# A change to a kernel

A Trainium2 kernel in raw Bass. Each change is traced through the code before it is run; then its result is given, and at the end why.

## The inputs

From the reference program:

~~~python
D_MODEL = 1024
BATCH = 1
SEQ = 512
DEPTH = 2
CTX_LEN = 256
GRID_W = 64
N_MIXERS = 2
N_HEADS = 8
HEAD_DIM = 64
V_DIM = 2 * HEAD_DIM
QK_WIDTH = N_HEADS * 2 * HEAD_DIM
V_WIDTH = N_HEADS * V_DIM
ROPE_THETA = 10000.0
ROPE_PAIRS = HEAD_DIM // 4
N_FOURIER_GROUPS = 4
FOURIER_GROUP = D_MODEL // N_FOURIER_GROUPS
D_FF = 2816
N_MOD = 9
Q_BLOCK = 128
EPS = 1e-6
N_ATTN_LAYERS = (DEPTH + N_MIXERS - 1) // N_MIXERS
N_FOURIER_LAYERS = DEPTH // N_MIXERS
DEPTH_2 = 1
NSA_HEADS = 8
NSA_KV_HEADS = 2
NSA_GROUP = NSA_HEADS // NSA_KV_HEADS
SWA_HEADS = 8
SWA_KV_HEADS = 2
SWA_GROUP = SWA_HEADS // SWA_KV_HEADS
NSA_WIDTH = NSA_HEADS * HEAD_DIM
SWA_WIDTH = SWA_HEADS * HEAD_DIM
NSA_KV_WIDTH = NSA_KV_HEADS * HEAD_DIM
SWA_KV_WIDTH = SWA_KV_HEADS * HEAD_DIM
CMP_LEN = 32
CMP_STRIDE = 16
CMP_HIDDEN = 256
SLC_LEN = 64
SLC_TOPK = 8
NSA_WINDOW = 256
SLC_QUERY_CHUNK = 64
SWA_WINDOW = 128
BAND_BLOCK = 128
N_GROUPS = 4
EXPERTS_PER_GROUP = 8
EXPERT_TOPK = 2
EXPERT_FF = 256
def setup_inputs(seed=0):
    out = dict(first_inputs(seed))
    for name, value in second_inputs(seed + 1).items():
        if name != "x":
            out[name + "_2"] = value
    return out
def setup_inputs(seed=0):
    import zlib
    import numpy as np
    out = dict(_drawn_inputs(seed))
    spreads = {}
    factors = {'attn_q_g': 4.855,
     'attn_k_g': 4.042,
     'attn_lam_q1': 3.201,
     'attn_lam_k1': 3.914,
     'attn_lam_q2': 3.43,
     'attn_lam_k2': 5.482,
     'norm_mix_g_2': 4.053,
     'cmp_pos_k_2': 6.729,
     'b_group_2': 27.456,
     'b_expert_2': 20.81,
     'norm_final_g_2': 8.048,
     'cmp_pos_v_2': 5.382,
     'sinks_2': 8.0,
     'norm_ffn_g_2': 5.878}
    for name, (base, spread) in spreads.items():
        noise = np.random.default_rng([zlib.crc32(name.encode()), seed]).standard_normal(out[name].shape)
        drawn = base * np.exp(spread * noise) if base else spread * noise
        out[name] = jnp.asarray(drawn.astype(out[name].dtype))
    for name, factor in factors.items():
        out[name] = (out[name] * factor).astype(out[name].dtype)
    return out
~~~

## The kernel

This version passes the check below. Parts that the changes do not touch are left out, as marked.

~~~python
from contextlib import ExitStack
import numpy as np
import concourse.bass as bass
from concourse import mybir
F32 = mybir.dt.float32
F32R = mybir.dt.float32r
ALU = mybir.AluOpType
ACT = mybir.ActivationFunctionType
AX_X = mybir.AxisListType.X
ds = bass.ds
P = 128
D = 1024
KD = D // P
NX = 512
NY = 256
NT = NX + NY
# ... lines 17 to 20 left out
CMP_LEN, CMP_STRIDE, CMP_HIDDEN = 32, 16, 256
CMP_BLOCKS = NX // CMP_STRIDE - CMP_LEN // CMP_STRIDE + 1
# ... lines 23 to 30 left out
HEADS = 8
HD = 64
KT = NT // P
# ... lines 34 to 39 left out
        self.sem = ctx.enter_context(nc.semaphore(name))
# ... lines 41 to 64 left out
def build(nc, io, ctx):
# ... lines 66 to 72 left out
    xy = sb("xy", [P, KD, NT])
    xy_at = nc.sbuf_base - KD * NT * 4
# ... lines 75 to 81 left out
    tmp = sb("tmp", [P, 2, NT])
    rstd = tmp[:, 1, :]
    bones = sb("bones", [P, P])
    ident = sb("ident", [P, P])
# ... lines 86 to 109 left out
    def placed(name, at, shape, dtype=F32):
        return nc.alloc_sbuf_tensor_at(name, shape, dtype, offset=area + at)[:]
# ... lines 112 to 128 left out
    def stage_buffers(tag, which=("big", "work"), own=None):
# ... lines 130 to 136 left out
        hbuf = sb("hbuf" + tag, [P, KD * NT], own)
        h = hbuf[:].rearrange("p (k n) -> p k n", k=KD)
        work = sb("work" + tag, [P, 12 * NT], own)
# ... lines 140 to 148 left out
    turn_done = [count(f"turned{s}") for s in range(1)]
# ... lines 150 to 192 left out
    fm = {n: count(("mixer_" if n[:3] == "wo_" else "first_") + n) for n in ("scaled", "in_high", "in_low", "w_high",
        "w_low", "product", "evacuated", "head_summed", "head_swapped", "rows_rooted", "rows_ready", "head_turned",
        "head_cos", "head_ready", "head_step", "tables_ready", "v_high", "v_low", "v_product",
        "v_evacuated", "lambda_exp", "scores", "top", "exp", "differences", "turned",
# ... lines 197 to 223 left out
    def keep_busy(pe, n, bank=4):
        for _ in range(n):
            pe.matmul(ps[:, bank, 0:P], ident[:], ident[:], start=True, stop=True)
    def spread_roots(pe, cols):
        keep_busy(pe, 3)
        pe.wait_ge(nm["rooted"].sem, nm["rooted"].at + 2)
        for j in range(cols // P):
            mm = pe.matmul(ps[:, 6 + j // 4, j % 4 * P:(j % 4 + 1) * P], inverse[:, 1, j:j + 1].to_broadcast([P, P]), ident[:],
# ... lines 232 to 315 left out
    def start(nxt):
# ... lines 317 to 322 left out
        sm = {n: count("start_" + n) for n in ("x", "product", "line", "turned", "mods")}
        xs = xy[:]
        with nc.Block() as block:
            @block.sync
            def _(sync):
                sync.dma_start(cond[:], io["cond_columns"]).then_inc(loaded.sem, 16)
                sync.dma_start(xs, io["xy"]).then_inc(sm["x"].sem, 16)
                for c, n in enumerate(parts):
# ... lines 331 to 333 left out
                    if c == 0:
                        for dst, name in ((chosen[:], "condition_rows"), (ident[:], "ident")):
# ... lines 336 to 343 left out
            def _(pe):
# ... lines 345 to 354 left out
                def turn(c):
# ... lines 356 to 359 left out
                    mm.then_inc(sm["turned"].sem, 1)
# ... lines 361 to 366 left out
                sum_squares(pe, NT, KD)
                product(2)
                spread_roots(pe, NT)
# ... lines 370 to 375 left out
            def _(vector):
# ... lines 377 to 379 left out
                clear_squares(vector, NT)
                for k in range(KD - 1):
                    add_square(vector, k, NT)
                vector.wait_ge(small_landed.sem, 32)
                vector.wait_ge(sm["turned"].sem, 1)
                last = MOD_BEFORE[0] - 1
                vector.tensor_tensor(mods[0][:, last, :], ps[:, 0, 0:2], bmod[:, last, :], ALU.add).then_inc(sm["mods"].sem, 1)
                for c in range(1, len(parts)):
                    if c == 2:
                        invert_roots(vector, NT)
                    vector.wait_ge(sm["turned"].sem, c + 1)
# ... lines 391 to 401 left out
            def _(scalar):
# ... lines 403 to 406 left out
                for k in range(KD):
                    square_tile(scalar, k, xs[:, k, :], NT)
                for c in range(len(parts)):
                    if c == 2:
                        token_roots(scalar, NT)
# ... lines 412 to 422 left out
    def split_ahead(eng, phases, split, item, before=None, early=False, pause=None):
# ... lines 424 to 449 left out
    def feed_forward(name, i, cols, gain, shift, gate, nxt, mod=None, rooted=False, table=None):
# ... lines 451 to 464 left out
        for c, tiles in enumerate(cuts):
            phases.append(("gate_up", tiles // 2, n, first // 2, tiles, io[name + "_gu"], first, (0, SLOT)))
            n += tiles // 2
            phases.append(("down", dturns, n, c * dturns, tiles, io[name + "_d"], 0, (first * P, (first + tiles) * P)))
            n += dturns
            first += tiles
# ... lines 471 to 500 left out
        with nc.Block() as block:
            @block.sync
            def _(sync):
                def load_slab(ph, t, s):
                    kind, turns, n1, turn0, tiles, w, slab0, (left, right) = ph
# ... lines 506 to 546 left out
            def _(pe):
# ... lines 548 to 557 left out
                def slab(ph, t, s, first):
                    kind, turns, n1, turn0, tiles = ph[:5]
# ... lines 560 to 565 left out
                    def hidden_ready(f):
                        if f in (0, tiles - 2, tiles - 1):
                            b = 1 if f == tiles - 1 else 0
# ... lines 569 to 593 left out
                    else:
                        pe.wait_ge(added[s].sem, t * ns + (r0[s] + turn0 * ns))
                        for c, (a, n) in enumerate(streams):
                            mm = three(down(s, c), lambda w, f: w[:, s, f * P:(f + 1) * P],
                                       lambda f: (a_high[:, f, a:a + n], a_low[:, f, a:a + n]), tiles,
# ... lines 599 to 719 left out
                                                        spread_row(c), ALU.mult, ALU.mult).then_inc(scaled.sem, 1)
                        if k > 0:
                            done = c * KD + k
                            vector.wait_ge(scaled.sem, z0 + done)
                            vector.wait_ge(in_high.sem, h0 + done)
                            vector.scalar_tensor_tensor(h_low[:, k - 1, a:a + n], full[:, k - 1, a:a + n],
                                                        shift[:, k - 1, c:c + 1], h_high[:, k - 1, a:a + n].bitcast(F32),
                                                        ALU.add, ALU.subtract).then_inc(in_low.sem, 1)
                vector.wait_ge(in_low.sem, j0 + KD * ns)
                split_ahead(vector, phases, split, item, before, True, None if mod is None else last_mods)
                for s in range(2):
                    vector.wait_ge(added[s].sem, r0[s] + len(cuts) * dturns * ns)
        if not rooted:
            normed(ns)
        if table is not None:
            tables.at += 16
        split_early()
        squares_taken()
        if mod is not None:
            small_landed.at += 48
            silu_done.at += 1
        for c in norm_names:
            c.at += KD * ns
        for s in range(2):
            ring.n[s] += slabs_of_slot
            high_done[s].at += slabs_of_slot
            slab_done[s].at += slabs_of_slot
            added[s].at += len(cuts) * dturns * ns
            for cs, n in ((silu_g, ns), (act_done, ns), (hidden_high, 1), (hidden_low, 1)):
                cs[s].at += KF // 2 * n
        own.close()
    def rows_of(i):
        return xy[:, :, i * P:(i + 1) * P]
    def own_rows(c):
        return bones[:, c * HD:c * HD + 1].to_broadcast([P, NX])
    def advance(counts, n):
        for c in counts:
            c.at += n
    def first_mixer(nxt):
        gain, shift, gate = mod_gain[0][:, 1], chunk(0, 3), chunk(0, 5)
        QT, T1 = NX // P, KD * P
        HB = 2 * HEADS
        K1 = 1024
        V = placed("V", 0, [P, KT, D])
        full = placed("first_h", 0, [P, KD, NT])
        rope = placed("rope_tables", 24 * K1, [P, 4, NX])
        Q = placed("Q", 32 * K1, [P, HEADS, NX])
        K = placed("K", 48 * K1, [P, HEADS, NT])
        h_high, h_low = placed("first_h_high", 72 * K1, [P, KD, NT], F32R), placed("first_h_low", 96 * K1, [P, KD, NT], F32R)
        sq = placed("head_squares", 136 * K1, [P, 2, NT])
        rows_k = placed("key_roots", 142 * K1, [P, NT])
        lamv = placed("lambdas", 142 * K1, [P, 4, HD])
        sines = placed("sine_tables", 28 * K1, [P, 2, NX])
        SWAP = [(n + 16) % 32 for n in range(32)]
        rows_q, part = tmp[:, 0, 0:NX], tmp[:, 1, 0:NX]
        homes = {"R": ring_at + 2 * SLOT * 4, "A": area + 120 * K1, "B": area + 128 * K1,
                 "X": area + 48 * K1, "Y": area + 56 * K1, "Z": area + 64 * K1}
        split = {}
        for name, at in homes.items():
            split[name] = [nc.alloc_sbuf_tensor_at(f"head_w_{part_}_{name}", [P, T1], F32R, offset=at + 4 * T1 * n)[:]
                           for n, part_ in enumerate(("high", "low"))]
        home_of = "RABXYZABRABRABRA"
        v_high = [nc.alloc_sbuf_tensor_at("value_w_high0", [P, KD, 2 * P], F32R, offset=homes["R"])[:],
                  nc.alloc_sbuf_tensor_at("value_w_high1", [P, KD, 2 * P], F32R, offset=homes["A"])[:]]
# ... lines 784 to 789 stand in the diff
        o_high, o_low = placed("out_high", 0, [P, HEADS, NX], F32R), placed("out_low", 16 * K1, [P, HEADS, NX], F32R)
        wo_high = [placed("out_w_high0", 112 * K1, [P, SLOT], F32R), placed("out_w_high1", 48 * K1, [P, SLOT], F32R)]
        wo_low = [placed("out_w_low0", 132 * K1, [P, SLOT], F32R), placed("out_w_low1", 56 * K1, [P, SLOT], F32R)]
        raw_tables = placed("raw_rope", 136 * K1, [P, 2, NX])
        swapped_gain = placed("swapped_gain", 140 * K1, [P, 2])
        n0 = list(ring.n)
        t0 = tables.at
        sums = slice(HD // 4 - 2, HD // 4)
        UNITS = 4 * KT
        BK = {4 + 2 * hd: hd for hd in range(HEADS)}
        def window(hd):
            return pick[:, HB - 2 - 2 * hd:2 * HB - 2 - 2 * hd]
        def spread(pe, bank, n, hd, rows):
            for c in range(2):
                mm = pe.matmul(ps[c * HD:(c + 1) * HD, bank, 0:n], ident[0:HB, 2 * hd + c:2 * hd + c + 1].to_broadcast([HB, HD]),
                               rows, start=True, stop=True)
            return mm
        def last_use(i):
            return max([j for j in range(i) if home_of[j] == home_of[i]], default=None)
        def w_low(eng, i):
            s = i // 2 % 2
            eng.wait_ge(fm["w_high"].sem, i + 1)
            high, low = split[home_of[i]]
            if i == 3:
                eng.wait_ge(fm["w_low"].sem, 3)
            eng.tensor_tensor(low, ring.buf[:, s, i % 2 * T1:(i % 2 + 1) * T1], high.bitcast(F32), ALU.subtract)\
                .then_inc(fm["w_low"].sem, 1)
        def evacuated_before_key(t):
            return (6, 8)[t] if t < 2 else 7 + t
        with nc.Block() as block:
            @block.sync
            def _(sync):
                for dst, name in ((bones[:], "bones"), (lamv[:], "lam"), (qkg[:], "qk_gain"),
                                  (subg[:, 0:1], "sub_gain"), (raw_tables, "rope"), (swapped_gain, "qk_gain_swapped")):
                    sync.dma_start(dst, io[name]).then_inc(tables.sem, 16)
                for i in range(2, 14):
                    s = i % 2
                    src = io["w_qk"][i] if i < 8 else io["w_v"][i - 8] if i < 12 else io["w_o"][i - 12]
                    if i < 10:
                        sync.wait_ge(fm["w_low"].sem, 2 * i - 2)
                    else:
                        sync.wait_ge(fm["v_low"].sem, i - 9)
                    sync.dma_start(ring.buf[:, s, :], src).then_inc(ring.landed[s], 16)
            @block.tensor
            def _(pe):
                sum_squares(pe, NT)
                spread_roots(pe, NT)
                keep_busy(pe, 9)
                def weights(i):
                    pe.wait_ge(fm["w_low"].sem, i + 1)
                    if i % 2:
                        pe.sem_inc(ring.used[i // 2 % 2], 1)
                def three(out, i, k, a, n, stop):
                    wh, wl = (w[:, k * P:(k + 1) * P] for w in split[home_of[i]])
                    pe.matmul(out, wh, h_high[:, k, a:a + n], start=(k == 0), stop=False)
                    pe.matmul(out, wh, h_low[:, k, a:a + n], start=False, stop=False)
                    return pe.matmul(out, wl, h_high[:, k, a:a + n], start=False, stop=stop)
                def square_sums(i):
                    pe.wait_ge(fm["evacuated"].sem, i + 1)
                    hd = i % HEADS
                    first, last = hd == 0, hd == HEADS - 1
                    if i < HEADS:
                        mm = pe.matmul(ps[0:HB, 6, :], window(hd), sq[:, i % 2, 0:NX], start=first, stop=last)
                    else:
                        pe.matmul(ps[0:HB, 4, :], window(hd), sq[:, i % 2, 0:NX], start=first, stop=last)
                        mm = pe.matmul(ps[0:HB, 5, 0:NY], window(hd), sq[:, i % 2, NX:NT], start=first, stop=last)
                    mm.then_inc(fm["head_summed"].sem, 1)
                def turn_head(i):
# ... lines 858 to 863 left out
                    if which:
                        mm = spread(pe, 5, NY, hd, rows[0:HB, NX:NT])
# ... lines 866 to 923 left out
            def _(scalar):
# ... lines 925 to 931 left out
                def evacuate(i):
                    scalar.wait_ge(fm["product"].sem, i + 1)
                    if i >= 2:
                        scalar.wait_ge(fm["head_summed"].sem, i - 1)
                    if i < HEADS:
                        scalar.activation(Q[:, i, :], ps[:, i % 4, :], ACT.Copy)
                        scalar.activation(sq[:, i % 2, 0:NX], ps[:, i % 4, :], ACT.Square).then_inc(fm["evacuated"].sem, 1)
                        return
                    t = i - HEADS
                    for c, (a, n) in enumerate(STREAMS):
                        scalar.activation(K[:, t, a:a + n], ps[:, 2 * (t % 2) + c, 0:n], ACT.Copy)
                        mm = scalar.activation(sq[:, i % 2, a:a + n], ps[:, 2 * (t % 2) + c, 0:n], ACT.Square)
                    mm.then_inc(fm["evacuated"].sem, 1)
# ... lines 945 to 953 left out
                token_roots(scalar, NT)
# ... lines 955 to 966 left out
                evacuate(0)
                evacuate(1)
# ... lines 969 to 972 left out
                for i in range(2, 5):
                    evacuate(i)
                w_high(8)
                for i in range(5, 7):
                    evacuate(i)
                w_high(9)
                evacuate(7)
                w_high(10)
                evacuate(8)
# ... lines 982 to 985 left out
                for i in range(9, 13):
                    evacuate(i)
                    w_high(i + 3)
                evacuate(13)
                evacuate(14)
                v_split(0)
                evacuate(15)
# ... lines 993 to 1017 left out
            def _(vector):
# ... lines 1019 to 1049 left out
                def finish_head(i):
# ... lines 1051 to 1057 left out
                    if which:
                        hstep_(vector.scalar_tensor_tensor(K[:, hd, NX:NT], K[:, hd, NX:NT], qkg[:, 1:2], ps[:, 5, 0:NY],
# ... lines 1060 to 1068 left out
                invert_roots(vector, NT)
# ... lines 1070 to 1078 left out
                for j in range(2):
                    hstep_(vector.tensor_scalar(rope[:, j, :], raw_tables[:, 0, :], qkg[:, j:j + 1], None, ALU.mult))
                    hstep_(vector.tensor_scalar(sines[:, j, :], raw_tables[:, 1, :], swapped_gain[:, j:j + 1], None, ALU.mult))
                    hstep_(vector.tensor_copy(pick[:, HB - 2 + j:HB - 1 + j], bones[:, j * HD:j * HD + 1]))
                    hstep_(vector.reduce_sum(lamt[:, j:j + 1], lamv[:, 2 * j, :], AX_X))
                hdone()
                vector.sem_inc(fm["tables_ready"].sem, 1)
                stream(1, {})
                for i in range(6, 11):
                    w_low(vector, i)
                vector.wait_ge(fm["rows_rooted"].sem, 1)
                vector.reciprocal(rows_q[0:HB], rows_q[0:HB]).then_inc(fm["rows_ready"].sem, 1)
                for t in range(5):
                    w_low(vector, 11 + t)
                    finish_head(t)
                finish_head(5)
                v_split(0)
                finish_head(6)
                v_split(1)
                finish_head(7)
                vector.wait_ge(fm["rows_rooted"].sem, 3)
                vector.reciprocal(rows_k[0:HB, :], rows_k[0:HB, :]).then_inc(fm["rows_ready"].sem, 1)
                for hd in range(HEADS):
                    finish_head(HEADS + hd)
                    if hd in (0, 3):
                        v_split(2 + hd // 3)
                vector.wait_ge(fm["lambda_exp"].sem, 1)
                hstep_(vector.tensor_tensor(lamt[:, 4:5], lamt[:, 3:4], lamt[:, 2:3], ALU.subtract))
                hdone()
                hstep_(vector.tensor_scalar(lamt[:, 5:6], lamt[:, 4:5], -LAMBDA_INIT, None, ALU.add))
                hdone()
                vector.wait_ge(fm["head_ready"].sem, 2 * HEADS)
        normed(2)
        tables.at += 16 * 6
        for s in range(2):
            ring.n[s] += 6
        tiles = HEADS * QT
        sc = ps[:, 0:4, :].rearrange("p (c b) n -> p c (b n)", c=2)
        tp = ps[:, 4:6, :].rearrange("p b n -> p (b n)")
        n1 = list(ring.n)
        with nc.Block() as block:
            @block.sync
            def _(sync):
                for i in range(2, 4):
                    s = i % 2
                    sync.wait_ge(ring.used[s], n1[s] + 1)
                    sync.dma_start(ring.buf[:, s, :], io["w_o"][i]).then_inc(ring.landed[s], 16)
                prefetch(sync, nxt, [n + 2 for n in n1])
            @block.tensor
            def _(pe):
                def scores(u):
                    hd, q = u // QT, u % QT
                    if u > 0:
                        pe.wait_ge(fm["top"].sem, 2 * u)
                    for a, n in STREAMS:
                        for c in range(2):
                            rows = slice(c * HD, (c + 1) * HD)
                            mm = pe.matmul(sc[:, c, a:a + n], Q[rows, hd, q * P:(q + 1) * P], K[rows, hd, a:a + n],
                                           start=True, stop=True)
                            if a > 0:
                                mm.then_inc(fm["scores"].sem, 1)
                def turn(u):
                    pe.wait_ge(fm["differences"].sem, u + 1)
# ... lines 1142 to 1148 stand in the diff
                        pe.wait_ge(fm["turned_copied"].sem, (hd + 1) * QT)
                        if hd > 0:
                            pe.wait_ge(fm["out_copied"].sem, hd)
                    for m in (2 * part, 2 * part + 1):
                        mm = pe.matmul(ps[:, 6, :], V[:, m, hd * P:(hd + 1) * P], aT[hd % 2][:, m, :],
                                       start=(m == 0), stop=(m == KT - 1))
                    if part == 2:
                        mm.then_inc(fm["values_done"].sem, 1)
                def out_sums(hd):
                    pe.wait_ge(fm["out_squared"].sem, hd + 1)
                    pe.matmul(ps[0:HEADS, 7, :], pick_one(hd), sqo[:, hd % 2, :], start=(hd == 0), stop=False)\
                        .then_inc(fm["out_summed"].sem, 1)
# ... lines 1161 to 1173 stand in the diff
                for hd in (HEADS - 2, HEADS - 1):
                    out_sums(hd)
                for q in range(QT):
                    mm = pe.matmul(ps[0:HEADS, 7, q * P:(q + 1) * P], total[:, 2, q:HEADS * QT:QT], ident[:],
                                   start=False, stop=(q == QT - 1))
                mm.then_inc(fm["out_summed"].sem, 1)
                pe.wait_ge(fm["out_root"].sem, 2)
                for j in range(HEADS):
                    if j >= 3:
                        pe.wait_ge(fm["out_normed"].sem, j - 2)
                    pe.matmul(ps[:, j % 3, :], ident[0:HEADS, j:j + 1].to_broadcast([HEADS, P]), rstd[0:HEADS, 0:NX],
                              start=True, stop=True).then_inc(fm["out_spread"].sem, 1)
                def three(m, k):
                    s = m // 2
                    at = slice((m % 2 * KD + k) * P, (m % 2 * KD + k + 1) * P)
                    out = ps[:, 3 + m % 4, :]
                    pe.matmul(out, wo_high[s % 2][:, at], o_high[:, k, :], start=(k == 0), stop=False)
                    pe.matmul(out, wo_high[s % 2][:, at], o_low[:, k, :], start=False, stop=False)
                    mm = pe.matmul(out, wo_low[s % 2][:, at], o_high[:, k, :], start=False, stop=(k == KD - 1))
                    if k == KD - 1:
                        mm.then_inc(fm["wo_product"].sem, 1)
                for s in range(4):
                    pe.wait_ge(fm["wo_low"].sem, s + 1)
                    pe.sem_inc(ring.used[s % 2], 1)
                    if s == 0:
                        for k in range(KD):
                            pe.wait_ge(fm["out_low"].sem, k + 1)
                            for m in range(2):
                                three(m, k)
                        continue
                    for m in (2 * s, 2 * s + 1):
                        if m >= 4:
                            pe.wait_ge(fm["wo_added"].sem, m - 3)
                        for k in range(KD):
                            three(m, k)
                pe.wait_ge(fm["wo_added"].sem, 6)
                keep_busy(pe, 9)
            @block.scalar
            def _(scalar):
                def evacuate(u):
                    hd, q = u // QT, u % QT
                    scalar.wait_ge(fm["turned"].sem, u + 1)
                    if q == 0 and hd > 1:
                        scalar.wait_ge(fm["values_done"].sem, hd - 1)
                    scalar.activation(aT[hd % 2][:, :, q * P:(q + 1) * P], tp[:, 0:NT].rearrange("p (m n) -> p m n", m=KT),
                                      ACT.Copy).then_inc(fm["turned_copied"].sem, 1)
                def square(hd):
                    scalar.wait_ge(fm["out_copied"].sem, hd + 1)
                    if hd >= 2:
                        scalar.wait_ge(fm["out_summed"].sem, hd - 1)
                    scalar.activation(sqo[:, hd % 2, :], O[:, hd, :], ACT.Square).then_inc(fm["out_squared"].sem, 1)
                def wo_split(s):
                    scalar.wait_ge(ring.landed[s % 2], 16 * (n1[s % 2] + s // 2 + 1))
                    if s >= 2:
# ... lines 1228 to 1243 stand in the diff
                square(HEADS - 1)
                scalar.activation(warm[:, 0:1], eps[:], ACT.Sqrt)
                scalar.wait_ge(fm["out_summed"].sem, HEADS + 1)
                scalar.activation(tmp[0:HEADS, 0, 0:NX], ps[0:HEADS, 7, :], ACT.Sqrt, scale=1.0 / P)\
                    .then_inc(fm["out_root"].sem, 1)
                for j in range(HEADS):
                    scalar.wait_ge(fm["out_normed"].sem, j + 1)
                    scalar.activation(o_high[:, j, :], O[:, j, :], ACT.Copy).then_inc(fm["out_high"].sem, 1)
                for s in (2, 3):
                    wo_split(s)
                for m in range(KD):
                    if m == KD - 1:
                        scalar.activation(warm[:, 0:1], eps[:], ACT.Sqrt)
                    scalar.wait_ge(fm["wo_added"].sem, m + 1)
                    square_tile(scalar, m, xy[:, m, 0:NX], NX)
            @block.vector
            def _(vector):
                def output(hd):
                    vector.wait_ge(fm["values_done"].sem, hd + 1)
                    vector.tensor_copy(O[:, hd, :], ps[:, 6, :]).then_inc(fm["out_copied"].sem, 1)
                def wo_split(s):
                    vector.wait_ge(fm["wo_high"].sem, s + 1)
                    vector.tensor_tensor(wo_low[s % 2], ring.buf[:, s % 2, :], wo_high[s % 2].bitcast(F32), ALU.subtract)\
                        .then_inc(fm["wo_low"].sem, 1)
                def residual(m):
                    vector.wait_ge(fm["wo_product"].sem, m + 1)
                    vector.scalar_tensor_tensor(xy[:, m, 0:NX], ps[:, 3 + m % 4, :], gate[:, m, 0:1], xy[:, m, 0:NX],
                                                ALU.mult, ALU.add).then_inc(fm["wo_added"].sem, 1)
                vector.memset(column[:], 0.0).then_inc(fm["column"].sem, 1)
                vector.wait_ge(fm["column"].sem, 1)
                vector.memset(column[:, HEADS - 1:HEADS], 1.0).then_inc(fm["column"].sem, 1)
                def negated(u):
                    for c in range(2):
# ... lines 1277 to 1283 stand in the diff
                negated(0)
# ... lines 1285 to 1292 stand in the diff
                    vector.wait_ge(fm["column_step"].sem, 2 * u + 1)
# ... lines 1294 to 1301 stand in the diff
                vector.scalar_tensor_tensor(total[:, 2, :], total[:, 0, :], EPS * P, total[:, 0, :], ALU.mult, ALU.mult)\
                    .then_inc(fm["column"].sem, 1)
                vector.wait_ge(fm["column"].sem, 3)
                output(HEADS - 1)
                wo_split(1)
                vector.wait_ge(fm["out_root"].sem, 1)
                vector.reciprocal(rstd[0:HEADS, 0:NX], tmp[0:HEADS, 0, 0:NX]).then_inc(fm["out_root"].sem, 1)
                for j in range(HEADS + 1):
                    if j < HEADS:
                        vector.wait_ge(fm["out_spread"].sem, j + 1)
                        vector.scalar_tensor_tensor(O[:, j, :], O[:, j, :], subg[:, 1:2], ps[:, j % 3, :], ALU.mult, ALU.mult)\
                            .then_inc(fm["out_normed"].sem, 1)
                    if j > 0:
                        vector.wait_ge(fm["out_high"].sem, j)
                        vector.tensor_tensor(o_low[:, j - 1, :], O[:, j - 1, :], o_high[:, j - 1, :].bitcast(F32),
                                             ALU.subtract).then_inc(fm["out_low"].sem, 1)
                clear_squares(vector, NX)
                residual(0)
                residual(1)
                for s in (2, 3):
                    wo_split(s)
                    residual(2 * s - 2)
                    residual(2 * s - 1)
                for m in range(4):
                    add_square(vector, m, NX)
                for m in (4, 5):
                    add_square(vector, m, NX)
                residual(6)
                add_square(vector, 6, NX)
                residual(7)
                vector.wait_ge(fm["wo_added"].sem, KD)
        squares_taken()
        for s in range(2):
            ring.n[s] += 2
        for name, n in (("wo_high", 4), ("wo_low", 4), ("wo_product", KD), ("wo_added", KD)):
            fm[name].at += n
    feature_table = ring.buf[:, 2, 0:D]
    def fourier_mixer(nxt):
        gain, shift, gate = mod_gain[1][:, 1], chunk(1, 3), chunk(1, 5)
        groups, TT, K1 = 4, NX // P, 1024
        C = 2 * (D // groups)
        units = groups * TT
        Y_high, Y_low = (placed(f"fourier_{p}", at * K1, [P, groups, TT, C], F32R) for p, at in (("high", 0), ("low", 32)))
        full = placed("fourier_input", 48 * K1, [P, KD, NX])
        cd_high, cd_low = (placed(f"dft_feature_{p}", at * K1, [P, 2, C], F32R) for p, at in (("high", 64), ("low", 68)))
        cn = placed("dft_token", 88 * K1, [P, 2 * TT, NX])
        cn_high, cn_low = (placed(f"dft_token_{p}", at * K1, [P, 2 * TT, NX], F32R) for p, at in (("high", 72), ("low", 88)))
        h_high, h_low = (placed(f"fourier_h_{p}", at * K1, [P, KD, NX], F32R) for p, at in (("high", 104), ("low", 120)))
        F_high, F_low = (placed(f"fourier_out_{p}", at * K1, [P, KD, NX], F32R) for p, at in (("high", 104), ("low", 120)))
        w_high = [nc.alloc_sbuf_tensor_at("fourier_w_high0", [P, SLOT], F32R, offset=ring_at + 2 * SLOT * 4)[:]] + \
            [placed(f"fourier_w_high{n}", 16 * (n - 1) * K1, [P, SLOT], F32R) for n in (1, 2, 3)]
        w_low = [placed("fourier_w_low0", 64 * K1, [P, SLOT], F32R)] + \
            [placed(f"fourier_w_low{n}", (16 * n - 8) * K1, [P, SLOT], F32R) for n in (1, 2, 3)]
        names = (scaled, in_high, in_low, nm["early_high"], nm["early_low"], proj_done[0], raw_done[0], raw_done[1],
                 fm["wo_high"], fm["wo_low"], fm["wo_product"], fm["wo_added"])
        z0, g0, j0, e0, l0, p0, a0, b0, h0, k0, o0, r0 = (c.at for c in names)
        t0, n0 = tables.at, list(ring.n)
        product, high, low = proj_done[0], raw_done[0], raw_done[1]
        with nc.Block() as block:
            @block.sync
            def _(sync):
                sync.dma_start(gains2[:], io["gains2"]).then_inc(tables.sem, 16)
                sync.dma_start(cn, io["dft_token"].rearrange("p c t n -> p (c t) n")).then_inc(tables.sem, 16)
# ... lines 1365 to 1423 left out
            def _(scalar):
# ... lines 1425 to 1428 left out
                def evacuate(i):
                    scalar.wait_ge(product.sem, p0 + i + 1)
                    bank = ps[:, i % 6, :]
                    if i < units:
                        scalar.activation(Y_high[:, i // TT, i % TT, :], bank, ACT.Copy).then_inc(high.sem, 1)
                    else:
                        scalar.activation(F_high[:, i - units, :], bank, ACT.Copy).then_inc(high.sem, 1)
# ... lines 1436 to 1446 left out
                for k in range(4, KD):
                    evacuate(k - 4)
                    input_high(k)
                scalar.wait_ge(tables.sem, t0 + 32)
                for i in range(4, units):
                    evacuate(i)
# ... lines 1453 to 1456 left out
                for i in range(units, units + KD):
                    evacuate(i)
# ... lines 1459 to 1479 left out
            def _(vector):
# ... lines 1481 to 1488 left out
                def evacuate(i):
                    vector.wait_ge(high.sem, a0 + i + 1)
                    bank = ps[:, i % 6, :]
                    if i < units:
                        at = (slice(None), i // TT, i % TT, slice(None))
                        vector.tensor_tensor(Y_low[at], bank, Y_high[at].bitcast(F32), ALU.subtract).then_inc(low.sem, 1)
                    else:
                        k = i - units
                        vector.tensor_tensor(F_low[:, k, :], bank, F_high[:, k, :].bitcast(F32), ALU.subtract).then_inc(low.sem, 1)
# ... lines 1498 to 1507 left out
                for k in range(KD + 1):
# ... lines 1509 to 1512 left out
                    if k >= 5:
                        evacuate(k - 5)
                for i in range(4, units):
                    evacuate(i)
                w_split(0)
                clear_squares(vector, NX)
                for i in range(units, units + KD):
                    evacuate(i)
# ... lines 1521 to 1537 left out
    def mixer_inputs(gain, F, G, full, split_h, split_w, V2, kcT, vc, nxt):
        TT, LP, NB, K1 = NX // P, CMP_LEN // 2, CMP_BLOCKS, 1024
# ... lines 1540 to 1547 left out
        v_parts = [(0, 5, nc.alloc_sbuf_tensor_at("value_w_high0", [P, 5, 3 * P], F32R, offset=ring_at + 2 * SLOT * 4)[:]),
                   (5, KD, placed("value_w_high1", 136 * K1, [P, KD - 5, 3 * P], F32R))]
        pos = placed("compress_positions", 140 * K1 + 512, [P, 2, LP, NB])
        w2 = placed("compress_w2", 144 * K1 + 512, [P, 2, 2, HD])
        w1 = [[placed(f"compress_w1_{v}{a}", (104 + 16 * a + 8 * v) * K1, [P, LP // 2, CMP_HIDDEN]) for a in range(2)] for v in range(2)]
# ... lines 1553 to 1563 left out
        with nc.Block() as block:
# ... lines 1565 to 1587 left out
            def _(pe):
# ... lines 1589 to 1635 left out
                def turn_hidden(v):
                    for k in range(2):
                        mm = pe.transpose(ps[:, 7 - 3 * v, k * 2 * NB:(k + 1) * 2 * NB], hid[0:2 * NB, v, k * P:(k + 1) * P],
                                          ident[0:2 * NB, 0:2 * NB])
                    mm.then_inc(turn_done[0].sem, 1)
                for m in range(TT):
                    mm = pe.transpose(ps[:, 4, m * P:(m + 1) * P], F[:, 15, m * P:(m + 1) * P], ident[:])
# ... lines 1643 to 1806 left out
    bm = {n: count("branch_" + n) for n in ("alibi", "scores0", "scores1", "scores_read", "biased", "weighted", "exp", "by_pool", "by_vec",
          "turned", "copied_act", "copied_vec", "values", "out_copied")}
# ... lines 1809 to 1817 left out
    def branches(block, F, V2, kcT, vc, Oab, O_high, O_low, w_high, w_low):
# ... lines 1819 to 1855 left out
        def _(pe):
            def scores(u):
                t, q = u // TT, u % TT
                if u > 0:
                    pe.wait_ge(bm["scores_read"].sem, 8 * u)
                for br, b in ((1, 0), (1, 1), (2, 0), (2, 1), (3, 0), (0, 1), (0, 0), (3, 1)):
                    tok = slice(q * P, (q + 1) * P)
                    if (br, b) == (3, 1):
                        pe.wait_ge(bm["scores0"].sem, 4 * u + 3)
                    key = kcT[half[b], :] if br == 0 else F[half[b], 7 + br, (q + 1) * P - width(br, q):(q + 1) * P]
                    pe.matmul(score_bank(q, b, br), F[half[b], t + (4 if br == 3 else 0), tok], key, start=True, stop=True)\
                        .then_inc(bm[f"scores{b}"].sem, 1)
            def turn(c):
# ... lines 1869 to 1878 left out
                for br, a in blks:
                    for b in range(2):
                        w = min(P, width(br, q))
                        mm = pe.transpose(ps[0:w, 6 + c % 2, n * P:(n + 1) * P], probs(q, b, br)[:, a * P:a * P + w], ident[:])
                        n += 1
                mm.then_inc(bm["turned"].sem, 1)
# ... lines 1885 to 1904 left out
            scores(0)
            scores(1)
            for u in range(UNITS):
                if u + 2 < UNITS:
                    scores(u + 2)
# ... lines 1910 to 1930 left out
        def _(vector):
# ... lines 1932 to 1935 left out
            def bias(u):
# ... lines 1937 to 1940 left out
                for b, br, s0, s1 in ((0, 1, 1, 0), (1, 1, 0, 1), (1, 2, 0, 3), (1, 0, 0, 3), (0, 2, 4, 0), (0, 0, 4, 0),
                                      (0, 3, 4, 4), (1, 3, 4, 4)):
                    for row, n in enumerate((s0, s1)):
                        if n:
                            vector.wait_ge(bm[f"scores{row}"].sem, 4 * u + n)
# ... lines 1946 to 1967 left out
            def copy(cs):
                for c in cs:
                    if by_act[c]:
                        continue
                    vector.wait_ge(bm["turned"].sem, c + 1)
# ... lines 1973 to 1996 left out
        def _(scalar):
# ... lines 1998 to 2006 left out
            def output(u):
                t, q = u // TT, u % TT
                scalar.wait_ge(bm["values"].sem, u + 1)
                scalar.activation(Oab[:, t:2 * TT:TT, q * P:(q + 1) * P],
                                  ps[:, 5, 0:2 * P].rearrange("p (o n) -> p o n", o=2), ACT.Copy)\
                    .then_inc(bm["out_copied"].sem, 1)
# ... lines 2013 to 2018 left out
            for u in range(UNITS):
                if u > 0:
                    output(u - 1)
                for c in of_unit[u][0:2]:
                    u_, blks = chunks[c]
                    w = CMP_BLOCKS if blks[0][0] == 0 else P
                    scalar.wait_ge(bm["turned"].sem, c + 1)
# ... lines 2026 to 2035 left out
            output(UNITS - 1)
# ... lines 2037 to 2047 left out
    def merge_and_route(block, G, O_high, O_low, U_high, U_low, w_high, w_low):
# ... lines 2049 to 2053 left out
        wr, rb, rev, base, slot_no, before, slot_table = (dst for dst, _, _ in router_tables())
# ... lines 2055 to 2074 left out
        NA = 2 * TT
# ... lines 2076 to 2078 left out
        placed = part(NA * P).rearrange("p (c n) -> p c n", c=NA)
# ... lines 2080 to 2092 left out
        def turned(i):
            return ps[:, 2 * (i % 2):2 * (i % 2) + 2, :].rearrange("p b n -> p (b n)")
        if True:
# ... lines 2096 to 2119 left out
            def _(vector):
# ... lines 2121 to 2215 left out
                for c in (slice(0, NA // 2), slice(NA // 2, NA)):
                    step(vector.tensor_tensor(placed[:, c], slot_in_pair.unsqueeze(1).to_broadcast([P, NA // 2, P]),
# ... lines 2218 to 2235 left out
            def _(scalar):
# ... lines 2237 to 2252 left out
                for i in range(TT):
                    scalar.wait_ge(turn_done[0].sem, u0 + i + 1)
                    scalar.activation(hT[:, i, :], turned(i), ACT.Copy, scale=inverse[:, 1, i:i + 1]).then_inc(turn_ev[0].sem, 1)
                scalar.wait_ge(dve_chain.sem, mark[0])
                scalar.activation(gs[:, :, 8:8 + NG], gs[:, :, 8:8 + NG], ACT.Exp).then_inc(exp_done[0].sem, 1)
                for i in range(TT, 2 * TT):
                    scalar.wait_ge(turn_done[0].sem, u0 + i + 1)
                    scalar.activation(rows_of(i - TT), turned(i).rearrange("p (k n) -> p k n", k=KD), ACT.Copy).then_inc(turn_ev[0].sem, 1)
# ... lines 2261 to 2263 left out
            def _(pe):
# ... lines 2265 to 2271 left out
                def turn(i, src):
                    if i >= 2:
                        pe.wait_ge(turn_ev[0].sem, v0 + i - 1)
                    for k in range(KD):
                        mm = pe.transpose(turned(i)[:, k * P:(k + 1) * P], src[:, k, i % TT * P:(i % TT + 1) * P], ident[:])
# ... lines 2277 to 2326 left out
                pe.matmul(ps[0:NE, 5, 2 * P:2 * P + EXTRAS], ident[0:NE, 0:NE], blocks.to_broadcast([NE, EXTRAS]), start=False, stop=True)
# ... lines 2328 to 2333 left out
                for c in range(NA):
                    if c % (NA // 2) == 0:
                        pe.wait_ge(dve_chain.sem, halves[c // (NA // 2)])
                    mm = pe.matmul(ps[:, 6, 0:2 * PAIRS], placed[:, c, :], ids[:, c, :], start=(c == 0), stop=(c == NA - 1))
# ... lines 2338 to 2366 left out
    def experts():
# ... lines 2368 to 2385 left out
        with nc.Block() as block:
# ... lines 2387 to 2431 left out
            def _(pe):
# ... lines 2433 to 2438 left out
                def turn(n):
# ... lines 2440 to 2443 left out
                    for k in range(KD):
                        mm = pe.transpose(rows_ps[:, k * P:(k + 1) * P], xin(n)[:, k * P:(k + 1) * P], ident[:])
# ... lines 2446 to 2459 left out
                def hidden_turn(n):
                    if n > 0:
                        pe.wait_ge(hidden_copied.sem, 2 * n)
                    for f in range(2):
                        pe.wait_ge(hidden_done.sem, 2 * n + f + 1)
                        pe.transpose(turned_ps[f], hidden[n % 2][:, f * P:(f + 1) * P], ident[:]).then_inc(hidden_turned.sem, 1)
# ... lines 2466 to 2599 left out
    feed_forward("ffn1", 0, NT, mod_gain[0][:, 0], chunk(0, 0), chunk(0, 2), two(io["w_qk"]), mod=0, rooted=True)
# ... lines 2601 to 2609 left out
    split_h = [placed(f"mixer_h_{p}", at * 1024, [P, KD, NX], F32R) for p, at in (("high", 72), ("low", 88))]
    split_w = [placed(f"mixer_w_{p}", at * 1024, [P, 2, SLOT], F32R) for p, at in (("high", 104), ("low", 120))]
# ... lines 2612 to 2614 left out
    work_at = nc.sbuf_base - 12 * NT * 4
    hbuf_at = work_at - KD * NT * 4
# ... lines 2617 to 2623 left out
    w_high = [placed("merge_w_high0", 136 * 1024, [P, SLOT], F32R), over("merge_w_high1", hbuf_at + KD * NX * 4, [P, SLOT])]
# ... lines 2625 to 2638 left out
def layouts(a):
# ... lines 2640 to 2642 left out
    L["ident"] = np.eye(P, dtype=np.float32)
# ... lines 2644 to 2683 left out
    LP = CMP_LEN // 2
# ... lines 2685 to 2715 left out
    L["xy"] = cols.reshape(KD, P, NT).transpose(1, 0, 2)
# ... lines 2717 to 2748 left out
~~~

## The check

Each version is built for the chip and then run in the instruction-level simulator with its race detector on. The run must end, and the outputs must be finite and agree with the reference within bounds. A version can fail by a data race, a semaphore race, a deadlock, NaN or inf, wrong values, a read of memory that it has not written, or a refusal by the build. The simulator fills memory that was never written with NaN and refuses most reads of bytes that still belong to an earlier tile.

## Change 1, to the kernel above

~~~diff
--- before.py
+++ after.py
@@ -784,6 +784,7 @@
         v_low = [nc.alloc_sbuf_tensor_at("value_w_low0", [P, KD, NT], F32R, offset=xy_at)[:, :, NX:NT],
                  nc.alloc_sbuf_tensor_at("value_w_low1", [P, KD, 2 * P], F32R, offset=homes["B"])[:]]
         pr = [placed(f"first_prob{b}", (120 + 6 * b) * K1, [P, 2, NT]) for b in range(2)]
+        weighed = [placed(f"first_weighed{b}", 4 * b * K1, [P, NT]) for b in range(2)]
         aT = [placed(f"first_turned{b}", (72 + 12 * b) * K1, [P, KT, NX]) for b in range(2)]
         O = placed("first_out", 96 * K1, [P, HEADS, NX])
         sqo = placed("out_squares", 140 * K1, [P, 2, NX])
@@ -1142,7 +1143,7 @@
                     if u > 0:
                         pe.wait_ge(fm["turned_copied"].sem, u)
                     for m in range(KT):
-                        mm = pe.transpose(tp[:, m * P:(m + 1) * P], pr[u % 2][:, 0, m * P:(m + 1) * P], ident[:])
+                        mm = pe.transpose(tp[:, m * P:(m + 1) * P], weighed[u % 2][:, m * P:(m + 1) * P], ident[:])
                     mm.then_inc(fm["turned"].sem, 1)
                 def values_product(hd, part):
                     if part == 0:
@@ -1161,13 +1162,14 @@
                 def pick_one(hd):
                     return column[:, HEADS - 1 - hd:2 * HEADS - 1 - hd]
                 scores(0)
+                scores(1)
                 for u in range(tiles):
-                    if u + 1 < tiles:
-                        scores(u + 1)
+                    if u + 2 < tiles:
+                        scores(u + 2)
                     turn(u)
                     if u >= QT and u % QT < 3:
                         values_product(u // QT - 1, u % QT)
-                    if u >= 2 * QT and u % QT == 1:
+                    if u >= 2 * QT and u % QT == 3:
                         out_sums(u // QT - 2)
                 for part in range(3):
                     values_product(HEADS - 1, part)
@@ -1228,16 +1230,17 @@
                         scalar.wait_ge(fm["wo_product"].sem, 2 * (s - 2) + 2)
                     scalar.activation(wo_high[s % 2], ring.buf[:, s % 2, :], ACT.Copy).then_inc(fm["wo_high"].sem, 1)
                 for u in range(tiles):
+                    if u >= 2:
+                        evacuate(u - 2)
                     for c in range(2):
                         scalar.wait_ge(fm["top"].sem, 2 * u + c + 1)
                         scalar.activation(pr[u % 2][:, c, :], pr[u % 2][:, c, :], ACT.Exp, bias=top[:, u % 2, c:c + 1], scale=-1.0,
                                           accum_out=total[:, c, u:u + 1]).then_inc(fm["exp"].sem, 1)
-                    if u > 0:
-                        evacuate(u - 1)
                     if u >= 2 * QT and u % QT == 0:
                         square(u // QT - 2)
                     if u == 1:
                         wo_split(0)
+                evacuate(tiles - 2)
                 evacuate(tiles - 1)
                 square(HEADS - 2)
                 wo_split(1)
@@ -1277,7 +1280,7 @@
                         vector.wait_ge(fm["scores"].sem, 2 * u + c + 1)
                         if u >= 2:
                             vector.wait_ge(fm["exp"].sem, 2 * (u - 2) + c + 1)
-                            vector.wait_ge(fm["turned"].sem, u - 1)
+                            vector.wait_ge(fm["differences"].sem, u - 1)
                         vector.tensor_tensor_reduce(pr[u % 2][:, c, :], sc[:, c, 0:NT], column[:, 0:1].to_broadcast([P, NT]), -1.0, 3e38,
                                                     ALU.add, ALU.min, top[:, u % 2, c:c + 1]).then_inc(fm["top"].sem, 1)
                 vector.wait_ge(fm["column"].sem, 2)
@@ -1285,8 +1288,6 @@
                 for u in range(tiles):
                     if u + 1 < tiles:
                         negated(u + 1)
-                    if u >= QT and u % QT == 3:
-                        output(u // QT - 1)
                     vector.wait_ge(fm["exp"].sem, 2 * u + 2)
                     weight = total[:, 2, u:u + 1]
                     vector.reciprocal(weight, total[:, 1, u:u + 1]).then_inc(fm["column_step"].sem, 1)
@@ -1294,8 +1295,12 @@
                     vector.scalar_tensor_tensor(weight, weight, lamt[:, 5:6], total[:, 0, u:u + 1], ALU.mult, ALU.mult)\
                         .then_inc(fm["column_step"].sem, 1)
                     vector.wait_ge(fm["column_step"].sem, 2 * u + 2)
-                    vector.scalar_tensor_tensor(pr[u % 2][:, 0, :], pr[u % 2][:, 1, :], weight, pr[u % 2][:, 0, :],
+                    if u >= 2:
+                        vector.wait_ge(fm["turned"].sem, u - 1)
+                    vector.scalar_tensor_tensor(weighed[u % 2], pr[u % 2][:, 1, :], weight, pr[u % 2][:, 0, :],
                                                 ALU.mult, ALU.add).then_inc(fm["differences"].sem, 1)
+                    if u >= QT and u % QT == 3:
+                        output(u // QT - 1)
                     if u == 2:
                         wo_split(0)
                 vector.wait_ge(fm["differences"].sem, tiles)
~~~

### Trace

1. Hunks in order.
 - Hunk 1 adds `weighed`: two [P, NT] F32 buffers at area + 0 and area + 4096, 3072 bytes each.
 - Hunk 2 makes `turn` transpose `weighed[u % 2]` instead of `pr[u % 2][:, 0]`.
 - Hunk 3 runs the PE scores two units ahead and moves `out_sums(u // QT - 2)` from `u % QT == 1` to `== 3`.
 - Hunk 4 puts scalar `evacuate(u - 2)` before the exps of u and adds `evacuate(tiles - 2)` after the loop.
 - Hunk 5 changes the wait in `negated` from `turned` to `differences`.
 - Hunks 6 and 7 move `output` after the differences, add a wait on `turned` and write `weighed[u % 2]`.

2. Legality of the new operands. `scalar_tensor_tensor(weighed[u % 2], pr[..][:, 1, :], weight, pr[..][:, 0, :], ...)` has 768 F32 elements in and out, all in SBUF over 128 partitions. `pe.transpose` reads a [P, P] F32 slice into `tp`. Shapes and memories match the old forms. Each `weighed[b]` is written whole before turn(u) waits for `differences >= u + 1`, so the name is never read unwritten.

3. Does the PE running ahead by two lock up? `QT` = 4 and `tiles` = 32.
 - First trips: scores(0), then scores(1) waits `top >= 2`, given by negated(0). At u=0, scores(2) waits `top >= 4`, from negated(1), which needs only scores(1). turn(0) waits `differences >= 1`. At u=1, scores(3) waits `top >= 6`; negated(2) runs in vector trip 1 and needs scores(2), exp(0) and differences 1, all earlier.
 - turn(1) needs `turned_copied >= 1`. Scalar trip 2 begins with evacuate(0), which needs only turn(0).
 - Middle trip u=8: scores(10) waits `top >= 20`, from negated(9) in vector trip 8. The trip before it ended with output(0), which needs `values_done >= 1` from PE trip 6. PE trip 6 needs negated(7) (vector trip 6), differences 7 and evacuate(5) (start of scalar trip 7). All are reachable.
 - Values of head 1 in PE trip 8 need `turned_copied >= 8`, from evacuate(7) at the start of scalar trip 9. Scalar trip 8 has square(0), fed by output(0).
 - Last trip u=31: turn(31) needs evacuate(30), which is the added line after the loop, and evacuate(31) follows turn(31).
 No cycle appears.

4. Do the moved sums hold? square(2) in scalar trip 16 waits `out_summed >= 1`, from PE trip 11. square(5) in trip 28 waits 4, from out_sums(3) in PE trip 23. The loop's last is out_sums(5) at u=31, and the two after it are heads 6 and 7. The count stays at eight.

5. Can `pr` be overwritten early? negated(u) writes `pr[u % 2]`. Its last readers are the exps of u-2, covered by the exp wait, and the differences of u-2, covered by `differences >= u - 1`. PE no longer reads `pr`. `top[:, u % 2]` is read only by those exps. This closes on those two waits.

6. Can `weighed[b]` be overwritten under its own transpose? At u=6 the vector waits `turned >= 5`, which turn(4) raises on its last transpose, and the Trainium skill's TensorE page says matmuls complete in program order. The pair is protected against itself.

7. What else lives at area + 0? `V = placed("V", 0, [P, KT, D])` is 6 × 1024 × 4 = 24576 bytes, area + 0 to 24 K. `placed` adds `area` to both. `V[:, 0, :]` is bytes 0 to 4095 and `V[:, 1, :]` is 4096 to 8191. So `weighed[0]` covers V[:, 0, 0:768] and `weighed[1]` covers V[:, 1, 0:768]: columns of heads 0 to 5 in key tiles 0 and 1. Is V still live? `values_product` in this same block reads `V[:, m, hd * P:(hd + 1) * P]` for m = 0 to 5, for every head. It is live through the whole loop. The write at u=0 destroys V[:, 0, 0:768] and the write at u=1 destroys V[:, 1, 0:768], long before values_product(0, 0) in PE trip 4.

8. Is the clobber also unordered? First candidate: vector write u=6 to `weighed[0]` against values_product(0, 0), m=0. Vector trip 6 starts with negated(7), which waits on scores(7). PE issues scores(7) in trip 5, after values_product(0, 0), so in-order completion covers this pair.
 Second candidate: vector write u=5 to `weighed[1]` against values_product(0, 0), m=1, reading V[:, 1, 0:128] at byte 4096.
 - Vector waits before the write: scores(6) through negated(6), `exp >= 12`, `turned >= 4`. PE issues scores(6) in trip 4 before turn(4), and turn(3) is older still. None covers values_product(0, 0), which follows turn(4).
 - PE waits before the read: `differences >= 5` (write u=4), `turned_copied >= 4` (evacuate(3)). Scalar does evacuate(3) before the exps of 5, so that signal does not imply write u=5 either.
 Neither side orders the other. Bytes 4096 to 4607 are written by VectorE and read by TensorE with nothing between.

9. Does it recur? Head 1, part 0 in PE trip 8 needs differences 9 and evacuate(7); vector write u=9 needs scores(10), issued before turn(8), and `turned >= 8`. The same gap exists over V[:, 1, 128:256]. Heads up to 5 repeat it.

10. `o_high` also begins at area + 0. Its writes follow `out_normed`, hence `out_root`, hence the final sums, after every turn. That overlap in place is ordered.

11. Weighing. The rest of the pipelining, including waits, counts and buffer reuse, holds. The placement of `weighed` over live V does two things: it makes the attention output finite but wrong on any schedule, and it leaves the u=5 vector write unordered with the m=1 matmul of values_product(0, 0). The missing order is a fact of the semaphores on every schedule and is met during the run, before outputs can be compared. The forecast is a data race reported first, with wrong values behind it.

Verdict before the run: it fails with a data race (chance of passing: 2 in 100).

### Result

The version read memory that it had not written, or went out of bounds.

~~~text
RuntimeError: Attempt to read data for sbuf tensor V_4362 (id: 59) accessed memory that's potentially conflicting with
  - first_weighed0_4391 (line 111, 
~~~

## Trying a fix

Step 7 found this fault: `V_4362` is the live V whose read is refused, and `first_weighed0_4391` is `weighed[0]`, placed over it. The message is cut after "line 111,". The repair needs 8 K of dead space; the rope tables' 24 to 32 K are dead in this block.

~~~diff
--- before.py
+++ after.py
@@ -785,5 +785,5 @@
                  nc.alloc_sbuf_tensor_at("value_w_low1", [P, KD, 2 * P], F32R, offset=homes["B"])[:]]
         pr = [placed(f"first_prob{b}", (120 + 6 * b) * K1, [P, 2, NT]) for b in range(2)]
-        weighed = [placed(f"first_weighed{b}", 4 * b * K1, [P, NT]) for b in range(2)]
+        weighed = [placed(f"first_weighed{b}", (24 + 4 * b) * K1, [P, NT]) for b in range(2)]
         aT = [placed(f"first_turned{b}", (72 + 12 * b) * K1, [P, KT, NX]) for b in range(2)]
         O = placed("first_out", 96 * K1, [P, HEADS, NX])
~~~

The buffers now take 24 to 27 K and 28 to 31 K, between the end of V at 24 K and Q at 32 K. The rope and sine tables there serve the preceding block. `o_low` reuses the range only after `out_spread`, which PE signals after every turn. No count changes. The remaining risk is a fault in the two-ahead pipelining that the early stop hid; the waits recounted for `pr`, `aT` and `sqo` hold. Chance of passing: 92 in 100.

The patched version passed the check.

The run confirms that moving `weighed` off V removes the refused read; no further fault shows. The patched version was not run on a chip. The patch cures the fault, adds no wait and gives up no part of the change. "The repair needs 8 K of dead space" is too high: two buffers of 3072 bytes need 6144, and the 4 K step makes them span 7 K. No other printed place needs mending.

## Why change 1 failed

A buffer placed at a hand-picked offset must not be written over bytes whose present contents another tensor still has to supply to a read; it may reuse them once its first write is ordered after the last such read, as `o_high` does with V. The rule comes from `placed`, which adds only `area`, and from the check's refusal of conflicting bytes. Before the change the differences went into `pr[u % 2][:, 0, :]`, at 120 K and above, so no write in the loop reached V. By the code's addresses a chip would multiply by overwritten values, so it would be harmed too (not run).

The trace in hindsight. Step 11 went wrong. Step 7 had found the cause, but step 11 ranked the result as "a data race reported first, with wrong values behind it" and never weighed the check's own rules on refused reads. It assumed that the clobber would show only as wrong numbers when the outputs were compared.

The order was already on the page. Step 8 shows that the m = 0 pair is ordered: `differences` of 5 before the read, scores(7) before the write at u = 6. Its unordered pair concerns m = 1, which the loop `for m in (2 * part, 2 * part + 1)` issues after m = 0. The read certain to find foreign bytes therefore comes first.

Step 2 looked for unwritten reads only under the new name and did not ask it of `V`.

The m = 1 race of step 8 follows from the printed waits, but no result shows it. The patched version does not have it, since `weighed` and V no longer share bytes.

To carry over. When a new buffer is placed at a hand-picked offset, compare its byte range with every tensor still to be read. If a live one is covered and the first read is ordered after the overwrite, expect this simulator, which refuses most such reads, to refuse that read before a race on a later read or wrong outputs are reported.
